# A change to a kernel

A Trainium2 kernel in raw Bass. Each change is traced through the code before it is run; then its result is given, and at the end why.

## The inputs

From the reference program:

~~~python
D_MODEL = 1024
BATCH = 1
SEQ = 256
DEPTH = 1
DEC_BATCH = 8
DEC_SEQ = 4
PAST_LEN = 2048
PAGE_SIZE = 128
ML_H = 4
ML_DK = 128
ML_DV = 128
ML_W = ML_H * ML_DV
MLSTM_CHUNK = 64
GD_H = 4
GD_DK = 128
GD_DV = 128
GD_W = GD_H * GD_DV
GD_CONV_CH = 2 * GD_H * GD_DK + GD_W
CONV_W = 4
GDN_CHUNK = 64
XA_H = 4
XA_DH = 128
XA_W = XA_H * XA_DH
MEM_LEN = 256
N_GROUPS = 4
EXPERTS_PER_GROUP = 4
N_EXPERTS = N_GROUPS * EXPERTS_PER_GROUP
TOP_K_IN_GROUP = 2
D_EXPERT = 512
EPS = 1e-6
IN_SIZES = (ML_H * ML_DK, ML_H * ML_DK, ML_W, ML_H, ML_H, ML_W,
            GD_CONV_CH, GD_H, GD_H, GD_W,
            XA_W,
            D_MODEL, D_MODEL, D_MODEL)
N_IN = sum(IN_SIZES)
kernel_name = 'hybrid_mlstm_gdn_memxattn_hmoe_step'
~~~

## The kernel

This version passes the check below. Parts that the changes do not touch are left out, as marked.

~~~python
from contextlib import ExitStack
import numpy as np
import concourse.bass as bass
from concourse import mybir
F32 = mybir.dt.float32
I32 = mybir.dt.int32
ALU = mybir.AluOpType
ACT = mybir.ActivationFunctionType
AX = mybir.AxisListType
D = 1024
KD = D // 128
SEQ, NB, DS = 256, 8, 4
NS = NB * DS
T = SEQ + NS
TILES = [(0, 128), (128, 128), (SEQ, NS)]
H, DH = 4, 128
# ... lines 17 to 25 left out
G, EG = 4, 4
E = G * EG
SLOTS = 64
EPS = 1e-6
NEG = -1e30
RING, UNIT = 6, 4096
RING0 = 4
NSCRAP = 40
ARENA, SMALL = 19056, 1620
# ... lines 35 to 45 left out
C_ID, C_NEGP, C_NEGS, C_LVL = 0, 128, 256, 288
# ... lines 47 to 52 left out
C_N = C_FIRST + 3 * EG
C_RST = C_N
# ... lines 55 to 61 stand in the diff
    t[:, C_ID:C_ID + 128] = s == l
    t[:, C_NEGP:C_NEGP + 128] = np.where((s // L == l // L) & (s <= l), 0, NEG)
    t[:NS, C_NEGS:C_NEGS + NS] = np.where((s // DS == l // DS) & (s <= l), 0, NEG)[:NS, :NS]
# ... lines 65 to 78 left out
def bc(ap, *shape):
    return ap.to_broadcast(list(shape))
def build(nc, a, out):
# ... lines 82 to 87 left out
    cst = sb("cst", 128, C_N)
# ... lines 89 to 92 left out
    arena = sb("arena", 128, ARENA)
    flag = ctx.enter_context(nc.sbuf_tensor("flag", [1, 1], I32))
    PS = ctx.enter_context(nc.psum_tensor("PS", [128, 8, 512], F32))
    ident = cst[:, C_ID:C_ID + 128]
# ... lines 97 to 107 left out
    def place(start, *shape):
        n = int(np.prod(shape[1:]))
        assert start + n <= ARENA, (start, shape)
        v = arena[0:shape[0], start:start + n]
        if len(shape) == 3:
            v = v.rearrange("p (a b) -> p a b", b=shape[2])
# ... lines 114 to 123 stand in the diff
    gffn = tiny(128, KD)
    bias4 = tiny(H, 5)
    brb = tiny(128, 20)
# ... lines 127 to 132 left out
    rst = tiny(128, 3)
# ... lines 134 to 136 left out
    full = [sem(f"full{b}") for b in range(8)]
    free = [sem(f"free{b}") for b in range(8)]
    ring_full = [sem(f"ring_full{s}") for s in range(RING + 2)]
    uses, count = {}, [0] * 8
    def filled(name):
        b, n = uses[name]
        return full[b], n + 1
    def bank_of(name):
        return PS[:, uses[name][0], :]
    def freed(name):
        return free[uses[name][0]]
# ... lines 148 to 157 left out
    S = {}
    def sg(name):
        if name not in S:
            S[name] = sem(name)
        return S[name]
    def taken(name):
        b, n = uses[name]
        return free[b], n + 1
# ... lines 166 to 225 left out
    mixT, p = place(p, 128, KD, T)
# ... lines 227 to 266 left out
    vnb[1], q = spare(q, NS, NB, DH)
    x2, p = place(ARENA - 3 * D, 128, 3, D)
    sid = ctx.enter_context(nc.sbuf_tensor("sid", [128, 6], mybir.dt.uint32))
# ... lines 270 to 276 stand in the diff
    assert p <= PAIRS_AT
    xg1, p = place(PAIRS_AT + 2 * UNIT, 128, D)
    assert p <= ARENA - 3 * D
    xg = [xg0, xg1]
    gat = ring[:, 0:2, :].rearrange("p a b -> p (a b)")[:, 0:6 * D].rearrange("p (t k n) -> p t k n", t=3, k=2)
    gfin = hT[:, :, :].rearrange("p a b -> p (a b)")[:, 0:D]
    outp = [hT[:, :, :].rearrange("p a b -> p (a b)")[:, D:2 * D],
# ... lines 284 to 289 stand in the diff
    slot0, rank2, past, sidf, w_in_pass = (route[:, 12 * E + 8 * j:12 * E + 8 * j + 6] for j in range(5))
    ea = route[:, 256:768].rearrange("p (a b) -> p a b", a=2)
    LG = tiny(128, 3, 20)
# ... lines 293 to 301 left out
    wr = tiny(128, KD, 20)
# ... lines 303 to 340 left out
    def unit_ready(name):
        n = unit_no[name]
# ... lines 343 to 360 stand in the diff
                   for s_ in range(8)]
    def pair_no(kind, e, g):
        return 6 * g + G_PAIRS.index(("gu", e) if kind in "gu" else ("d", e // 2))
    def gslot(kind, e, g):
        return PAIR_SLOTS[pair_no(kind, e, g) % NPAIR] + ((kind == "u") if kind in "gu" else e % 2)
    def gunits(s_):
        if s_ < RING:
            return ring[:, s_:s_ + 2, :]
        return arena[:, PAIRS_AT:PAIRS_AT + 2 * UNIT].rearrange("p (a b) -> p a b", a=2)
# ... lines 370 to 375 stand in the diff
        return ring_full[s_], p * (16 * 6 * G // NPAIR) + 16 * (before + pair_no(kind, e, g) // NPAIR + 1)
# ... lines 377 to 379 left out
    def gfilled(kind, j, p, g):
        b, n = g_order(kind, j, p, g)
        return full[b], n + 1
    def gtaken(kind, j, p, g):
        b, n = g_order(kind, j, p, g)
        return free[b], n
    def moved(kind, j, p, g):
        b, n = g_order(kind, j, p, g)
        return free[b], n + 1
    def gbank(kind, j):
        return PS[:, g_uses[(kind, j)][0], :]
    def gfull(kind, j):
        return full[g_uses[(kind, j)][0]]
    def gfree(kind, j):
        return free[g_uses[(kind, j)][0]]
# ... lines 395 to 400 left out
    def _(pe):
        def use(name, b):
            uses[name] = (b, count[b])
            if count[b]:
                pe.wait_ge(free[b], count[b])
            count[b] += 1
            return PS[:, b, :]
        def turn_rows(j, banks):
            n = NS if j == 2 else 128
            for hf, b in enumerate(banks):
                o = use(("xT", j, hf), b)
                for c in range(4):
                    ins = pe.transpose(o[:, c * n:(c + 1) * n],
                                       xin[0:n, j, 512 * hf + 128 * c:512 * hf + 128 * c + 128],
                                       ident[0:n, 0:n])
                ins.then_inc(full[b], 1)
# ... lines 417 to 423 stand in the diff
        turn_rows(4, (2, 3))
        def samples(o, src, chunks, w, done):
# ... lines 426 to 430 left out
        def project(name, src, tiles, banks):
            pe.wait_ge(*unit_ready(name))
            for t, b in zip(tiles, banks):
                t0, n = TILES[t]
                o = use((name, t), b)
                if t == 2:
                    samples(o, src, KD, lambda k: unit(name)[:, 512 * k:512 * k + 512], full[b])
                    continue
                for k in range(KD):
                    ins = pe.matmul(o[0:n, :], src[:, k, t0:t0 + n], unit(name)[:, 512 * k:512 * k + 512],
                                    start=(k == 0), stop=(k == KD - 1))
                ins.then_inc(full[b], 1)
            unit_last[name] = (name, tiles[-1])
# ... lines 444 to 459 left out
        for hf in range(2):
# ... lines 461 to 531 left out
        for t, (t0, n) in enumerate(TILES):
# ... lines 533 to 632 left out
        for t, (t0, n) in enumerate(TILES):
# ... lines 634 to 743 left out
        for t, (t0, n) in enumerate(TILES):
# ... lines 745 to 881 left out
        def turn_mixed(t, hf):
            pe.wait_ge(sg("mixed"), 3 * hf + t + 1)
            t0, n = TILES[t]
            o = use(("mixT", t, hf), hf)
            if t == 2:
                pe.transpose(o[:, 0:128], mixs[:, hf, :], ident).then_inc(full[hf], 1)
                return
            for c in range(4):
                ins = pe.transpose(o[:, c * n:(c + 1) * n],
                                   mixed[0:n, t, 512 * hf + 128 * c:512 * hf + 128 * c + 128],
                                   ident[0:n, 0:n])
            ins.then_inc(full[hf], 1)
        for nn in range(2):
            for t in range(3):
                for x in ((0, 1, 2) if nn else (2,)) if t < 2 else (3,):
# ... lines 897 to 936 stand in the diff
        o = use("rank", 2)
        for t, (t0, n) in enumerate(TILES):
            for u in range(t + 1):
                ins = pe.matmul(o[0:n, E * t:E * t + E],
                                cst[0:n, C_TRI:C_TRI + n] if u == t else ones[:, 0:n],
                                msk[0:TILES[u][1], u, :], start=(u == 0), stop=(u == t))
# ... lines 943 to 949 stand in the diff
            pe.wait_ge(sg(f"xg{pr_}"), 16 * (4 * p + (g + 1)))
            for hf in range(2):
                pe.wait_ge(*gtaken("xT", 2 * pr_ + hf, p, g))
                o = gbank("xT", 2 * pr_ + hf)
                for c in range(4):
                    ins = pe.transpose(o[:, 128 * c:128 * c + 128],
                                       xg[pr_][:, 512 * hf + 128 * c:512 * hf + 128 * c + 128], ident)
                ins.then_inc(gfull("xT", 2 * pr_ + hf), 1)
        def group(p, g):
# ... lines 959 to 1004 stand in the diff
        most = pe.value_load(flag[0:1, 0:1], min_val=0, max_val=T)
        with pe.If(most > SLOTS):
# ... lines 1007 to 1010 left out
    def _(sp):
        def load_unit(n, name, src):
            sp.dma_start(unit(name).rearrange("p (c n) -> p c n", c=src.shape[1]), src) \
                .then_inc(ring_full[n % RING0], 16)
        sp.dma_start(ident, a["table"][:, C_ID:C_ID + 128]).then_inc(sg("id_in"), 16)
        for j in (3, 4):
# ... lines 1017 to 1023 stand in the diff
                     a["state_mlstm_n"][0].rearrange("b h k -> (b h) k")).then_inc(sg("vrow_in"), 16)
        for k in range(0, KD, 2):
            sp.dma_start(unit("kvK")[:, 512 * k:512 * k + 1024].rearrange("p (c n) -> p c n", c=2),
                         units[0][1][:, k:k + 2, :]).then_inc(ring_full[0] if k == 6 else sg(f"kvK{k // 2}"), 16)
        for j, (t0, n) in enumerate(TILES):
            x = a["x_prompt"][0, t0:t0 + n, :] if j < 2 else a["x_sample"].rearrange("b s d -> (b s) d")
            sp.dma_start(xin[0:n, j, :], x).then_inc(sg(f"xin{j}"), 16)
        load_unit(1, *units[1])
        sp.dma_start(cst[:, C_NEGP:C_N], a["table"][:, C_NEGP:C_N]).then_inc(sg("cst_in"), 16)
# ... lines 1033 to 1037 left out
        for n, (name, src) in enumerate(units[2:], 2):
# ... lines 1039 to 1049 left out
        def load_pairs(p):
            first = isinstance(p, int)
            for q in range(6 * G):
# ... lines 1053 to 1055 left out
                if q >= NPAIR:
                    sp.wait_ge(*last_reader(q - NPAIR, p))
                elif not first:
                    sp.wait_ge(*last_reader(q - NPAIR + 6 * G, p - 1))
                elif s_ == 4:
# ... lines 1061 to 1067 stand in the diff
                for kd_, ex in ((("g", e), ("u", e)) if kind == "gu" else (("d", 2 * e), ("d", 2 * e + 1))):
                    w = a[{"g": "w_exp_gate", "u": "w_exp_up", "d": "w_exp_down"}[kd_]][0, EG * g + ex]
                    if kd_ == "d":
# ... lines 1071 to 1078 stand in the diff
        with sp.If(most > SLOTS):
# ... lines 1080 to 1088 stand in the diff
    def _(pool):
        small_in = sg("small_in")
        for dst, src in ((bias4[:, 0:1], a["b_igate"][0]), (bias4[:, 1:2], a["b_fgate"][0]),
                         (bias4[:, 2:3], a["dt_bias"][0]), (bias4[:, 3:4], a["a_log"][0])):
            pool.dma_start(dst, src.rearrange("(n a) -> n a", a=1)).then_inc(small_in, 16)
        pool.dma_start(brb[:, 0:G], a["b_router_group"][0].partition_broadcast(128)).then_inc(small_in, 16)
        pool.dma_start(brb[:, G:20], a["b_router_expert"][0].partition_broadcast(128)).then_inc(small_in, 16)
        pool.dma_start(rset, a["table"][0:H, C_RST:C_RST + T]).then_inc(small_in, 16)
        pool.dma_start(m0, a["state_mlstm_m"][0].rearrange("b h -> h b"), allow_slow_non_contiguous=True) \
            .then_inc(small_in, 16)
        pool.dma_start(gffn, a["norm_ffn"][0].rearrange("(p c) -> p c", c=KD)).then_inc(small_in, 16)
# ... lines 1100 to 1105 left out
        for m in range(2):
            pool.wait_ge(*taken(("kvK", m)))
            pool.dma_start(out["mem_k"][0, 0, 128 * m:128 * m + 128].rearrange("m h d -> m (h d)"),
                           memk[:, m, :]).then_inc(sg("memk_out"), 16)
# ... lines 1110 to 1118 stand in the diff
                        allow_slow_non_contiguous=True) \
# ... lines 1120 to 1167 left out
        pool.wait_ge(*filled(("hbT", 2)))
# ... lines 1169 to 1175 stand in the diff
            if not isinstance(p, int):
                pool.wait_ge(sg("tick"), POOL_TICKS * (p - 1) + (ticks[0] + 1))
                pool.tensor_tensor(tick, ident[0:1, 0:1], ident[0:1, 0:1], ALU.mult).then_inc(sg("tick"), 1)
                ticks[0] += 1
        def scatter_rows():
            for t, (t0, n) in enumerate(TILES):
                for k in range(2):
                    pool.indirect_dma_start(xrows, bass.IndirectOffsetOnAxis(sid[0:n, 2 * t + k:2 * t + k + 1], 0),
# ... lines 1184 to 1206 stand in the diff
            for pr_ in range(2):
# ... lines 1208 to 1220 stand in the diff
        pool.wait_ge(sg("sid"), 1)
        scatter_rows()
        for g in range(G):
            slots_group(0, g)
# ... lines 1225 to 1240 left out
    def _(act):
        def run(o, i, f, **kw):
            return act.activation(o, i, f, **kw)
# ... lines 1244 to 1254 left out
        def copy_out(name, o, i, scale=1.0, wait=True):
# ... lines 1256 to 1258 left out
        def rows_out(name, t, o, scale, f=ACT.Copy, done=None):
# ... lines 1260 to 1262 left out
            else:
                for c in range(4):
                    ins = run(o[0:NS, t, 128 * c:128 * c + 128], bank_of((name, t))[NS * c:NS * c + NS, 0:128], f,
                              scale=scale)
# ... lines 1267 to 1271 left out
        for hf in range(2):
# ... lines 1273 to 1279 left out
        run(ROW_E, ROW_E, ACT.Ln, bias=1.0).then_inc(sg("rowL"), 1)
        for t, (t0, n) in enumerate(TILES):
            rows_out("q", t, q_t, 1.0)
        for t, (t0, n) in enumerate(TILES):
            rows_out("k", t, k_t, QSCALE)
        act.wait_ge(sg("rowX"), 1)
        run(STK_EN, ROW_M, ACT.Exp, scale=-1.0)
# ... lines 1287 to 1291 left out
        for t, (t0, n) in enumerate(TILES):
# ... lines 1293 to 1302 left out
        for t, (t0, n) in enumerate(TILES):
# ... lines 1304 to 1353 left out
        for t, (t0, n) in enumerate(TILES):
# ... lines 1355 to 1360 left out
        for t, (t0, n) in enumerate(TILES):
# ... lines 1362 to 1414 left out
        for t, (t0, n) in enumerate(TILES):
# ... lines 1416 to 1463 left out
            run(hs4[0:n, 7, :], hs4[0:n, 6, :], ACT.Exp, scale=-0.5).then_inc(sg("gs_r"), 1)
# ... lines 1465 to 1467 left out
        for nn in range(2):
# ... lines 1469 to 1473 left out
        def rms_x2(t, n, where):
            astep(run(where[0:n, :], x2[0:n, t, :], ACT.Square, accum_out=rst[0:n, t:t + 1]))
# ... lines 1476 to 1484 stand in the diff
        run(rt1[:, 5, :], rt1[:, 4, :], ACT.Exp).then_inc(sg("top_r"), 1)
# ... lines 1486 to 1507 stand in the diff
        most = act.value_load(flag[0:1, 0:1], min_val=0, max_val=T)
        with act.If(most > SLOTS):
            with act.Fori(1, PASSES) as p:
# ... lines 1511 to 1519 stand in the diff
        cp = dve.tensor_copy
        marks = [0]
        def mark(sem_, n=1):
            marks[0] = (marks[0] + 1) % NSCRAP
            dve.memset(scrap[:, marks[0]:marks[0] + 1], 0.0).then_inc(sem_, n)
        dve.wait_ge(*filled("vec"))
        cp(vecT, bank_of("vec")[:, 0:NV]).then_inc(freed("vec"), 1)
        dve.wait_ge(*taken("vec"))
        for j in (3, 4, 0, 1, 2):
# ... lines 1529 to 1533 left out
            for hf in range(2):
                g0 = (V_MEM if j > 2 else V_MIX) + 4 * hf
                dst = memT[:, 4 * hf:4 * hf + 4, 128 * (j - 3):128 * (j - 2)] if j > 2 else \
# ... lines 1537 to 1584 left out
        for t, (t0, n) in enumerate(TILES):
# ... lines 1586 to 1601 left out
        for t, (t0, n) in enumerate(TILES):
# ... lines 1603 to 1611 left out
        for t, (t0, n) in enumerate(TILES):
            for j, name in enumerate(("cols", "dec")):
                src = bank_of(name)[0:n, 128 * t:128 * t + 128].rearrange("p (q f) -> p q f", f=32)[:, :, 0:H]
# ... lines 1615 to 1618 left out
        for t, (t0, n) in enumerate(TILES):
# ... lines 1620 to 1644 left out
        for t, (t0, n) in enumerate(TILES):
# ... lines 1646 to 1756 left out
        def silu(g):
# ... lines 1758 to 1815 left out
        def merge_out(j, nn, t):
# ... lines 1817 to 1822 left out
            dst = mx if j == 0 else s
# ... lines 1824 to 1841 left out
        for t, (t0, n) in enumerate(TILES):
# ... lines 1843 to 1963 left out
            ts(brT[1][:, :, t0:t0 + n], bank_of(("hbT", t))[:, 0:H * n].rearrange("p (h l) -> p h l", h=H),
               vecT[:, V_GD:V_GD + 1], 0.5, ALU.mult, ALU.mult).then_inc(freed(("hbT", t)), 1)
        while parts_done[0] < len(PARTS):
            part()
        def mixed_out(t, hf):
            t0, n = TILES[t]
            dve.wait_ge(*filled(("mixT", t, hf)))
            ts(mixT[:, 4 * hf:4 * hf + 4, t0:t0 + n],
               bank_of(("mixT", t, hf))[:, 0:4 * n].rearrange("p (c l) -> p c l", c=4),
               0.5, None, ALU.mult).then_inc(freed(("mixT", t, hf)), 1)
        for nn in range(2):
            for t in range(3):
                merge_out(1, nn, t)
                mark(sg("mixed"))
# ... lines 1978 to 2015 stand in the diff
        flat = lambda x: x.rearrange("p t e -> p (t e)")
        w4 = lambda x: bc(x.unsqueeze(2), 128, 3, 4)
# ... lines 2018 to 2023 left out
        tt(rtmp, LG[:, :, 0:G], w4(rt1[:, 0, :]), ALU.subtract).then_inc(sg("lge"), 1)
# ... lines 2025 to 2061 left out
        for t, (t0, n) in enumerate(TILES):
# ... lines 2063 to 2076 left out
        dstep(tt(rt1[:, 6, :], rt1[:, 6, :], rt1[:, 3, :], ALU.mult))
# ... lines 2078 to 2093 stand in the diff
                dve.wait_ge(*gfilled("xT", j, p, g))
                tt(hg[:, 4 * hf:4 * hf + 4, 128 * pr_:128 * pr_ + 128], gbank("xT", j).rearrange("p (c l) -> p c l", c=4),
                   bc(gffn[:, 4 * hf:4 * hf + 4].unsqueeze(2), 128, 4, 128), ALU.mult).then_inc(gfree("xT", j), 1)
        def group(p, g):
            it = 4 * p + g
# ... lines 2099 to 2119 stand in the diff
        dve.wait_ge(sg("flag"), 1)
        most = dve.value_load(flag[0:1, 0:1], min_val=0, max_val=T)
        with dve.If(most > SLOTS):
            with dve.Fori(1, PASSES) as p:
                done = [0]
                def pass_step(ins):
# ... lines 2126 to 2132 stand in the diff
                pass_weights(pass_step)
# ... lines 2134 to 2145 stand in the diff
         ("C_p", (1, 1, H, DH, DH)), ("n_p", (1, 1, H, DH)), ("m_p", (1, 1, H)), ("S_p", (1, 1, H, DH, DH)),
# ... lines 2147 to 2165 left out
~~~

## The check

Each version is built for the chip and then run in the instruction-level simulator with its race detector on. The run must end, and the outputs must be finite and agree with the reference within bounds. A version can fail by a data race, a semaphore race, a deadlock, NaN or inf, wrong values, a read of memory that it has not written, or a refusal by the build. The simulator fills memory that was never written with NaN and refuses most reads of bytes that still belong to an earlier tile.

## Change 1, to the kernel above

~~~diff
--- before.py
+++ after.py
@@ -55,7 +55,7 @@
 C_Z = C_RST + T
 C_ALL = C_Z + D
 NONE = 4096.0
-PASS_STEPS, POOL_TICKS = 13, 18
+PASS_STEPS, POOL_TICKS = 13, 15
 def constants():
     t = np.zeros((128, C_ALL), np.float32)
     s, l = np.arange(128)[:, None], np.arange(128)[None, :]
@@ -114,10 +114,11 @@
         if len(shape) == 4:
             v = v.rearrange("p (a b c) -> p a b c", b=shape[2], c=shape[3])
         return v, start + n
-    NV = 2 * KD + H + 1 + NB * H
+    NV = 3 * KD + H + 1 + NB * H
     vecT = tiny(128, NV)
     tailT = tiny(128, NCT, HIST * (NB + 1))
-    V_MIX, V_MEM, V_ML, V_GD, V_N0 = 0, KD, 2 * KD, 2 * KD + H, 2 * KD + H + 1
+    V_MIX, V_MEM, V_ML, V_GD, V_FFN = 0, KD, 2 * KD, 2 * KD + H, 2 * KD + H + 1
+    V_N0 = V_FFN + KD
     cwT = tiny(128, NCT, NB * HIST + CW)
     ss = tiny(128, 5)
     rstd = tiny(128, 5)
@@ -270,7 +271,7 @@
     xrows = nc.dram_tensor("moe_in", (E * SLOTS, D), F32, kind="Internal").ap()
     zrows = nc.dram_tensor("moe_out", (E * SLOTS, D), F32, kind="Internal").ap()
     h2p, p = place(0, 128, 3, D)
-    h2T, p = place(p, 128, KD, T)
+    x2T, p = place(p, 128, KD, T)
     PAIRS_AT = 3 * D + 4 * SLOTS * KD + D
     hg, p = place(3 * D, 128, KD, 4 * SLOTS)
     xg0, p = place(p, 128, D)
@@ -284,6 +285,9 @@
             brT[2][:, :, :].rearrange("p a b -> p (a b)")[:, 0:D]]
     actb = brT[0][:, :, :].rearrange("p a b -> p (a b)")[:, 512:1024].rearrange("p (a b) -> p a b", a=2)
     actT = [brT[0][:, :, :].rearrange("p a b -> p (a b)")[:, 256 * j:256 * j + 256] for j in range(2)]
+    actT += [cst[:, C_LVL + 256 * j:C_LVL + 256 * j + 256] for j in range(2)]
+    OUT_ORDER = ((0, 0), (0, 1), (2, 0), (2, 1), (1, 0), (1, 1))
+    LAST_ORDER = (2, 0, 1)
     route = brT[1][:, :, :].rearrange("p a b -> p (a b)")
     sel = route[:, 0:6 * E].rearrange("p (t k e) -> p t k e", t=3, k=2)
     prod = route[:, 6 * E:12 * E].rearrange("p (t k e) -> p t k e", t=3, k=2)
@@ -343,18 +347,15 @@
         return ring_full[n % RING0], 16 * (n // RING0 + 1)
     def unit(name):
         return ring[:, unit_no[name] % RING0, :]
-    GROUP = []
-    for pr_ in range(2):
-        e0, e1 = 2 * pr_, 2 * pr_ + 1
-        GROUP += [("xT", 2 * pr_, (5, 7)[pr_]), ("xT", 2 * pr_ + 1, (6, 5)[pr_])]
-        GROUP += [("gu", e0, 0), ("gu", e1, 1), ("aT", e0, 2), ("aT", e1, 2)]
-        GROUP += [("dn", 2 * pr_, 3), ("dn", 2 * pr_ + 1, 4)]
+    GROUP = [("xT", j, (5, 6, 7, 5)[j]) for j in range(4)] + [("gu", e, e % 2) for e in range(4)]
+    GROUP += [("aT", e, 2) for e in range(4)] + [("dn", j, 3 + j % 2) for j in range(4)]
     g_uses, g_count = {}, [0] * 8
     for kind, j, b in GROUP:
         g_uses[(kind, j)] = (b, g_count[b])
         g_count[b] += 1
     g_base = [0] * 8
-    G_PAIRS = [("gu", 0), ("gu", 1), ("d", 0), ("gu", 2), ("gu", 3), ("d", 1)]
+    G_PAIRS = [("gu", 0), ("gu", 1), ("gu", 2), ("gu", 3), ("d", 0), ("d", 1)]
+    Z_SIGNALS = (16 * G, 16 * G + 16)
     PAIR_SLOTS = [4, 2, 6, 0]
     NPAIR = len(PAIR_SLOTS)
     slot_before = [max((n for n in range(NU) if n % RING0 == s_), default=-1) if s_ < RING0 else -1
@@ -370,6 +371,11 @@
     def gunit(kind, e, g):
         s_ = gslot(kind, e, g)
         return ring[:, s_, :] if s_ < RING else arena[:, PAIRS_AT + (s_ - RING) * UNIT:PAIRS_AT + (s_ - RING + 1) * UNIT]
+    def pair_rows(rows, pr_, g):
+        r = SLOTS * (EG * g + 2 * pr_)
+        return rows[r:r + 2 * SLOTS, :]
+    def z_written(pr_, p, g):
+        return sg(f"z_out{pr_}"), Z_SIGNALS[pr_] * p + 16 * g
     def gready(kind, e, p, g):
         s_ = gslot(kind, e, g)
         before = slot_before[s_] // RING0 + 1
@@ -417,7 +423,7 @@
         pe.wait_ge(sg("id_in"), 16)
         pe.wait_ge(sg("xin3"), 16)
         turn_rows(3, (0, 1))
-        pe.wait_ge(sg("vrow_in"), 16 * 5)
+        pe.wait_ge(sg("vrow_in"), 16 * 6)
         o = use("vec", 6)
         pe.transpose(o[:, 0:NV], vrow, ident[0:NV, 0:NV]).then_inc(full[6], 1)
         pe.wait_ge(sg("xin4"), 16)
@@ -897,40 +903,50 @@
                     merge_part(1, nn, t, x)
                 if nn == 1:
                     turn_mixed(t, 0)
-        for t in range(3):
-            turn_mixed(t, 1)
-        for t in range(3):
+        def project_out(t, nn):
             pe.wait_ge(*taken(("mixT", t, 0)))
             pe.wait_ge(*taken(("mixT", t, 1)))
-            for nn in range(2):
-                project(("out", nn), mixT, (t,), (2 + (2 * t + nn) % 4,))
-        def turn_h2(t):
+            project(("out", nn), mixT, (t,), (2 + OUT_ORDER.index((t, nn)) % 4,))
+        def turn_x2(t, hf):
             t0, n = TILES[t]
-            pe.wait_ge(sg("h2p"), t + 1)
-            for hf in range(2):
-                o = use(("h2T", t, hf), 6 + hf)
-                for c in range(4):
-                    ins = pe.transpose(o[:, c * n:(c + 1) * n],
-                                       h2p[0:n, t, 512 * hf + 128 * c:512 * hf + 128 * c + 128],
-                                       ident[0:n, 0:n])
-                ins.then_inc(full[6 + hf], 1)
+            pe.wait_ge(*taken((("out", hf), t)))
+            o = use(("x2T", t, hf), 6 + hf)
+            for c in range(4):
+                ins = pe.transpose(o[:, c * n:(c + 1) * n], x2[0:n, t, 512 * hf + 128 * c:512 * hf + 128 * c + 128],
+                                   ident[0:n, 0:n])
+            ins.then_inc(full[6 + hf], 1)
+        def logits(t):
+            t0, n = TILES[t]
+            for k in range(KD):
+                if k % 4 == 0:
+                    pe.wait_ge(*taken(("x2T", t, k // 4)))
+                ins = pe.matmul(lg[0:n, 20 * t:20 * t + 20], x2T[:, k, t0:t0 + n], wr[:, k, :],
+                                start=(k == 0), stop=(k == KD - 1))
+            return ins
         def keep_busy(n):
+            pe.wait_ge(free[3], count[3])
             for _ in range(n):
                 pe.matmul(PS[:, 3, :], ident, cst[:, 0:512], start=True, stop=True)
+        turn_mixed(0, 1)
+        project_out(0, 0)
+        turn_mixed(1, 1)
+        turn_mixed(2, 1)
+        project_out(0, 1)
+        project_out(2, 0)
+        project_out(2, 1)
+        turn_x2(0, 0)
+        turn_x2(0, 1)
+        project_out(1, 0)
+        turn_x2(2, 0)
+        turn_x2(2, 1)
         pe.wait_ge(sg("wr_in"), 32)
         lg = use("lg", 1)
-        turn_h2(0)
-        pe.wait_ge(free[3], count[3])
-        keep_busy(4)
-        for t, (t0, n) in enumerate(TILES):
-            if t < 2:
-                turn_h2(t + 1)
-            pe.wait_ge(*taken(("h2T", t, 0)))
-            pe.wait_ge(*taken(("h2T", t, 1)))
-            for k in range(KD):
-                ins = pe.matmul(lg[0:n, 20 * t:20 * t + 20], h2T[:, k, t0:t0 + n], wr[:, k, :],
-                                start=(k == 0), stop=(k == KD - 1))
-        ins.then_inc(full[1], 1)
+        logits(0)
+        project_out(1, 1)
+        turn_x2(1, 0)
+        logits(2)
+        turn_x2(1, 1)
+        logits(1).then_inc(full[1], 1)
         keep_busy(4)
         pe.wait_ge(sg("msk"), 1)
         pe.wait_ge(sg("ones"), 1)
@@ -943,7 +959,7 @@
         for u, (t0, n) in enumerate(TILES):
             ins = pe.matmul(o[0:1, 3 * E:4 * E], ones[0:n, 0:1], msk[0:n, u, :], start=(u == 0), stop=(u == 2))
         ins.then_inc(full[2], 1)
-        keep_busy(12)
+        keep_busy(15)
         for b in range(8):
             g_base[b] = count[b]
         def turn_slots(pr_, p, g):
@@ -959,46 +975,59 @@
             if g == 0:
                 turn_slots(0, p, 0)
                 turn_slots(1, p, 0)
-            for pr_ in range(2):
-                for e in (2 * pr_, 2 * pr_ + 1):
-                    pe.wait_ge(*gready("g", e, p, g))
-                    pe.wait_ge(*gready("u", e, p, g))
-                    pe.wait_ge(*gtaken("gu", e, p, g))
-                    o = gbank("gu", e)
-                    w = gunits(gslot("g", e, g))
-                    for k in range(KD):
-                        if e % 2 == 0 and k % 4 == 0:
-                            pe.wait_ge(*moved("xT", 2 * pr_ + k // 4, p, g))
-                        for hf in range(2):
-                            ins = pe.matmul(o[64 * hf:64 * hf + 64, :], hg[:, k, 64 * e:64 * e + 64],
-                                            w[:, :, 512 * k + 256 * hf:512 * k + 256 * hf + 256],
-                                            start=(k == 0), stop=(k == KD - 1))
-                    ins.then_inc(gfull("gu", e), 1)
-                if g < G - 1:
-                    turn_slots(pr_, p, g + 1)
-                for e in (2 * pr_, 2 * pr_ + 1):
-                    pe.wait_ge(sg("act"), (4 * p + g) * 4 + (e + 1))
-                    pe.wait_ge(*gtaken("aT", e, p, g))
-                    o = gbank("aT", e)
-                    for c in range(2):
-                        ins = pe.transpose(o[:, 128 * c:128 * c + 128], actb[:, e % 2, 128 * c:128 * c + 128], ident)
-                    ins.then_inc(gfull("aT", e), 1)
-                for e in (2 * pr_, 2 * pr_ + 1):
-                    pe.wait_ge(*moved("aT", e, p, g))
-                for x in range(2):
-                    pe.wait_ge(*gready("d", 2 * pr_ + x, p, g))
-                for nn in range(2):
-                    pe.wait_ge(*gtaken("dn", 2 * pr_ + nn, p, g))
-                for nn in range(2):
-                    o = gbank("dn", 2 * pr_ + nn)
-                    for c in range(4):
-                        hf, cc = c // 2, c % 2
-                        for x in range(2):
-                            w = gunit("d", 2 * pr_ + x, g)[:, D * c + 512 * nn:D * c + 512 * nn + 512]
-                            ins = pe.matmul(o[64 * x:64 * x + 64, :],
-                                            actT[x][:, 128 * cc + 64 * hf:128 * cc + 64 * hf + 64], w,
-                                            start=(c == 0), stop=(c == 3))
-                    ins.then_inc(gfull("dn", 2 * pr_ + nn), 1)
+            for e in range(EG):
+                gate_up(e, p, g)
+                if e == 1 and g < G - 1:
+                    turn_slots(0, p, g + 1)
+                if e == 2:
+                    turn_act(0, p, g)
+                    turn_act(1, p, g)
+                if e == 3 and g < G - 1:
+                    turn_slots(1, p, g + 1)
+            turn_act(2, p, g)
+            down(0, p, g)
+            turn_act(3, p, g)
+            down(1, p, g)
+        def gate_up(e, p, g):
+            pe.wait_ge(*gready("g", e, p, g))
+            pe.wait_ge(*gready("u", e, p, g))
+            pe.wait_ge(*gtaken("gu", e, p, g))
+            o = gbank("gu", e)
+            w = gunits(gslot("g", e, g))
+            for k in range(KD):
+                if e % 2 == 0 and k % 4 == 0:
+                    pe.wait_ge(*moved("xT", e + k // 4, p, g))
+                for hf in range(2):
+                    ins = pe.matmul(o[64 * hf:64 * hf + 64, :], hg[:, k, 64 * e:64 * e + 64],
+                                    w[:, :, 512 * k + 256 * hf:512 * k + 256 * hf + 256],
+                                    start=(k == 0), stop=(k == KD - 1))
+            ins.then_inc(gfull("gu", e), 1)
+        def turn_act(e, p, g):
+            pe.wait_ge(sg("act"), (4 * p + g) * 4 + (e + 1))
+            pe.wait_ge(*gtaken("aT", e, p, g))
+            o = gbank("aT", e)
+            for c in range(2):
+                ins = pe.transpose(o[:, 128 * c:128 * c + 128], actb[:, e % 2, 128 * c:128 * c + 128], ident)
+            ins.then_inc(gfull("aT", e), 1)
+        def down(pr_, p, g):
+            for e in (2 * pr_, 2 * pr_ + 1):
+                pe.wait_ge(*moved("aT", e, p, g))
+            for nn in range(2):
+                if (g, pr_, nn) == (G - 1, 1, 0):
+                    pe.wait_ge(sg("d_half"), 32 * (p + 1))
+                else:
+                    for x in range(2):
+                        pe.wait_ge(*gready("d", 2 * pr_ + x, p, g))
+                pe.wait_ge(*gtaken("dn", 2 * pr_ + nn, p, g))
+                o = gbank("dn", 2 * pr_ + nn)
+                for c in range(4):
+                    hf, cc = c // 2, c % 2
+                    for x in range(2):
+                        w = gunit("d", 2 * pr_ + x, g)[:, D * c + 512 * nn:D * c + 512 * nn + 512]
+                        ins = pe.matmul(o[64 * x:64 * x + 64, :],
+                                        actT[2 * pr_ + x][:, 128 * cc + 64 * hf:128 * cc + 64 * hf + 64], w,
+                                        start=(c == 0), stop=(c == 3))
+                ins.then_inc(gfull("dn", 2 * pr_ + nn), 1)
         for g in range(G):
             group(0, g)
         pe.wait_ge(sg("flag"), 1)
@@ -1017,7 +1046,7 @@
             sp.dma_start(xin[:, j, :], a["mem_prompt"][0, 128 * (j - 3):128 * (j - 2), :]).then_inc(sg(f"xin{j}"), 16)
         r = 0
         for x, n in ((a["norm_mix"][0], KD), (a["mem_norm"][0], KD), (a["mlstm_norm"][0], H),
-                     (a["gdn_norm"][0], 1)):
+                     (a["gdn_norm"][0], 1), (a["norm_ffn"][0], KD)):
             sp.dma_start(vrow[r:r + n, :], x.rearrange("(r c) -> r c", c=128)).then_inc(sg("vrow_in"), 16)
             r += n
         sp.dma_start(vrow[r:r + NB * H, :],
@@ -1061,7 +1090,7 @@
                     sp.wait_ge(*filled(("hbT", 2)))
                     sp.wait_ge(sg("Ss_out"), 16 * H)
                 elif s_ == 6:
-                    sp.wait_ge(*filled((("out", 1), 2)))
+                    sp.wait_ge(*filled((("out", 1), 1)))
                 else:
                     for x in (s_, s_ + 1):
                         sp.wait_ge(*filled(unit_last[units[slot_before[x]][0]]))
@@ -1071,8 +1100,25 @@
                         src = w.rearrange("(c p) n -> p c n", p=128)
                     else:
                         src = w.rearrange("(p c) n -> p c n", p=128)
-                    sp.dma_start(gunit(kd_, ex, g).rearrange("p (c n) -> p c n", c=4 if kd_ == "d" else 8),
-                                 src).then_inc(ring_full[gslot(kd_, ex, g)], 16)
+                    dst = gunit(kd_, ex, g).rearrange("p (c n) -> p c n", c=4 if kd_ == "d" else 8)
+                    if q == 6 * G - 1:
+                        sp.dma_start(dst[:, :, 0:512], src[:, :, 0:512]).then_inc(sg("d_half"), 16)
+                    else:
+                        sp.dma_start(dst, src).then_inc(ring_full[gslot(kd_, ex, g)], 16)
+                if q == NPAIR - 1:
+                    sp.wait_ge(sg("x_out"), 96 * (p + 1))
+                    for pr_ in range(2):
+                        sp.dma_start(xg[pr_], pair_rows(xrows, pr_, 0)).then_inc(sg(f"xg{pr_}"), 16)
+                if q == 6 * G - 1:
+                    for ex in (2, 3):
+                        src = a["w_exp_down"][0, EG * g + ex].rearrange("(c p) n -> p c n", p=128)
+                        dst = gunit("d", ex, g).rearrange("p (c n) -> p c n", c=4)
+                        sp.dma_start(dst[:, :, 512:1024], src[:, :, 512:1024]) \
+                            .then_inc(ring_full[gslot("d", ex, g)], 16)
+            for nn in range(2):
+                sp.wait_ge(*moved("dn", 2 + nn, p, G - 1))
+                sp.dma_start(pair_rows(zrows, 1, G - 1)[:, 512 * nn:512 * nn + 512],
+                             outp[1][:, 512 * nn:512 * nn + 512]).then_inc(sg("z_out1"), 16)
         load_pairs(0)
         sp.wait_ge(sg("flag"), 1)
         most = sp.value_load(flag[0:1, 0:1], min_val=0, max_val=T)
@@ -1080,9 +1126,10 @@
             with sp.Fori(1, PASSES) as p:
                 sp.wait_ge(sg("added"), p)
                 load_pairs(p)
-        for t, (t0, n) in enumerate(TILES):
+        for i, t in enumerate(LAST_ORDER):
+            t0, n = TILES[t]
             y = out["y_prompt"][0, t0:t0 + n, :] if t < 2 else out["y_sample"].rearrange("b s d -> (b s) d")
-            sp.wait_ge(sg("y"), t + 1)
+            sp.wait_ge(sg("y"), i + 1)
             sp.dma_start(y, x2[0:n, t, :]).then_inc(sg("y_out"), 16)
         sp.wait_ge(sg("y_out"), 48)
     @block.gpsimd
@@ -1110,9 +1157,9 @@
             pool.wait_ge(*taken(("kvV", m)))
             pool.dma_start(out["mem_v"][0, 0, 128 * m:128 * m + 128].rearrange("m h d -> m (h d)"),
                            memv[:, m, :]).then_inc(sg("kv_out"), 16)
-        pool.dma_start(wr[:, :, 0:G], a["w_router_group"][0].rearrange("(p c) n -> p c n", c=KD)) \
+        pool.dma_start(wr[:, :, 0:G], a["w_router_group"][0].rearrange("(c p) n -> p c n", p=128)) \
             .then_inc(sg("wr_in"), 16)
-        pool.dma_start(wr[:, :, G:20], a["w_router_expert"][0].rearrange("(p c) n -> p c n", c=KD)) \
+        pool.dma_start(wr[:, :, G:20], a["w_router_expert"][0].rearrange("(c p) n -> p c n", p=128)) \
             .then_inc(sg("wr_in"), 16)
         pool.wait_ge(sg("rows"), 1)
         pool.dma_start(out["m_p"][0].rearrange("b h -> h b"), ROW_M[:, SEQ - 1:SEQ],
@@ -1169,7 +1216,7 @@
         for t, (t0, n) in enumerate(TILES):
             x = a["x_prompt"][0, t0:t0 + n, :] if t < 2 else a["x_sample"].rearrange("b s d -> (b s) d")
             pool.dma_start(x2[0:n, t, :], x).then_inc(sg("x2_in"), 16)
-        pool.wait_ge(*filled((("out", 1), 2)))
+        pool.wait_ge(*filled((("out", 1), 1)))
         pool.dma_start(gfin, a["final_norm"].partition_broadcast(128)).then_inc(sg("gfin_in"), 16)
         ticks = [0]
         def waited(p):
@@ -1184,23 +1231,18 @@
                                             h2p[0:n, t, :], None, bounds_check=E * SLOTS - 1, oob_is_err=False) \
                         .then_inc(sg("x_out"), 16)
         def gather_rows(signal):
-            for t, (t0, n) in enumerate(TILES):
+            for t in LAST_ORDER:
+                n = TILES[t][1]
                 for k in range(2):
                     pool.indirect_dma_start(gat[0:n, t, k, :], None, zrows,
                                             bass.IndirectOffsetOnAxis(sid[0:n, 2 * t + k:2 * t + k + 1], 0),
                                             bounds_check=E * SLOTS - 1, oob_is_err=False) \
                         .then_inc(sg(f"{signal}{t}"), 16)
-        def pair_rows(rows, pr_, g):
-            r = SLOTS * (EG * g + 2 * pr_)
-            return rows[r:r + 2 * SLOTS, :]
         def read_slots(pr_, p, g):
             waited(p)
             pool.dma_start(xg[pr_], pair_rows(xrows, pr_, g)).then_inc(sg(f"xg{pr_}"), 16)
         def slots_group(p, g):
             if g == 0:
-                pool.wait_ge(sg("x_out"), 96 * (p + 1))
-                read_slots(0, p, 0)
-                read_slots(1, p, 0)
                 for pr_ in range(2):
                     pool.wait_ge(*gfilled("xT", 2 * pr_ + 1, p, 0))
                     read_slots(pr_, p, 1)
@@ -1208,13 +1250,16 @@
                 if g + 2 < G:
                     pool.wait_ge(*gfilled("xT", 2 * pr_ + 1, p, g + 1))
                     read_slots(pr_, p, g + 2)
+            for pr_ in range(2):
+                if (g, pr_) == (G - 1, 1):
+                    continue
                 for nn in range(2):
                     pool.wait_ge(*moved("dn", 2 * pr_ + nn, p, g))
                 waited(p)
                 pool.dma_start(pair_rows(zrows, pr_, g), outp[pr_]).then_inc(sg(f"z_out{pr_}"), 16)
             if g == G - 1:
                 for pr_ in range(2):
-                    pool.wait_ge(sg(f"z_out{pr_}"), 16 * G * (p + 1))
+                    pool.wait_ge(sg(f"z_out{pr_}"), Z_SIGNALS[pr_] * (p + 1))
                 waited(p)
         pool.memset(tick, 0.0).then_inc(sg("tick"), 1)
         pool.wait_ge(sg("zeroed"), 32)
@@ -1476,9 +1521,14 @@
             astep(run(rst[0:n, t:t + 1], rst[0:n, t:t + 1], ACT.Ln, scale=1.0 / D, bias=EPS))
             run(rst[0:n, t:t + 1], rst[0:n, t:t + 1], ACT.Exp, scale=-0.5).then_inc(sg("rst"), 1)
         act.preload_act_table_set("natural_log_exp_and_others")
-        for t, (t0, n) in enumerate(TILES):
-            act.wait_ge(sg("x2"), t + 1)
+        for i, t in enumerate((0, 2, 1)):
+            n = TILES[t][1]
+            for nn in range(2):
+                act.wait_ge(*taken((("out", nn), t)))
             rms_x2(t, n, outp[0])
+            act.wait_ge(sg("rst"), i + 1)
+            act.mul(h2p[0:n, t, :].rearrange("p (c f) -> p f c", c=KD), x2[0:n, t, :].rearrange("p (f c) -> p f c", c=KD),
+                    rst[0:n, t:t + 1]).then_inc(sg("h2p"), 1)
         act.wait_ge(sg("lge"), 1)
         run(rtmp, rtmp, ACT.Exp).then_inc(sg("lge_r"), 1)
         act.wait_ge(sg("top"), 1)
@@ -1486,22 +1536,29 @@
         act.preload_act_table_set("exp_and_others")
         def group(p, g):
             it = 4 * p + g
-            for pr_ in range(2):
-                for e in (2 * pr_, 2 * pr_ + 1):
-                    act.wait_ge(*gfilled("gu", e, p, g))
-                    act.wait_ge(sg("ea_free"), it * 4 + (e + 1))
-                    run(ea[:, e % 2, :], gbank("gu", e)[:, 0:256], ACT.Tanh, scale=0.5).then_inc(sg("ea"), 1)
-                for e in (2 * pr_, 2 * pr_ + 1):
-                    act.wait_ge(*gfilled("aT", e, p, g))
-                    if e >= 2:
-                        act.wait_ge(*gfilled("dn", 1, p, g))
-                    elif g or not isinstance(p, int):
-                        act.wait_ge(*gfilled("dn", 3, p, g - 1))
-                    run(actT[e % 2], gbank("aT", e)[:, 0:256], ACT.Copy).then_inc(gfree("aT", e), 1)
+            def half_sigmoid(e):
+                act.wait_ge(*gfilled("gu", e, p, g))
+                act.wait_ge(sg("ea_free"), it * 4 + (e + 1))
+                run(ea[:, e % 2, :], gbank("gu", e)[:, 0:256], ACT.Tanh, scale=0.5).then_inc(sg("ea"), 1)
+            def act_out(e):
+                act.wait_ge(*gfilled("aT", e, p, g))
+                if g or not isinstance(p, int):
+                    act.wait_ge(*gfilled("dn", 2 * (e // 2) + 1, p, g - 1))
+                run(actT[e], gbank("aT", e)[:, 0:256], ACT.Copy).then_inc(gfree("aT", e), 1)
+            def down_out(pr_):
                 act.wait_ge(*gfilled("dn", 2 * pr_, p, g))
                 if g or not isinstance(p, int):
-                    act.wait_ge(sg(f"z_out{pr_}"), it * 16)
+                    act.wait_ge(*z_written(pr_, p, g))
                 run(outp[pr_][:, 0:512], gbank("dn", 2 * pr_), ACT.Copy).then_inc(gfree("dn", 2 * pr_), 1)
+            for e in range(3):
+                half_sigmoid(e)
+            act_out(0)
+            act_out(1)
+            half_sigmoid(3)
+            act_out(2)
+            down_out(0)
+            act_out(3)
+            down_out(1)
         for g in range(G):
             group(0, g)
         act.wait_ge(sg("flag"), 1)
@@ -1511,9 +1568,9 @@
                 for g in range(G):
                     group(p, g)
         act.preload_act_table_set("natural_log_exp_and_others")
-        for t, (t0, n) in enumerate(TILES):
-            act.wait_ge(sg("x3"), t + 1)
-            rms_x2(t, n, xg[0])
+        for i, t in enumerate(LAST_ORDER):
+            act.wait_ge(sg("x3"), i + 1)
+            rms_x2(t, TILES[t][1], xg[0])
     @block.vector
     def _(dve):
         tt, ts, stt = dve.tensor_tensor, dve.tensor_scalar, dve.scalar_tensor_tensor
@@ -1978,38 +2035,40 @@
         for t in range(3):
             mixed_out(t, 1)
         dve.wait_ge(sg("x2_in"), 48)
-        def scale_x2(t):
-            n = TILES[t][1]
-            dve.wait_ge(sg("rst"), t + 1)
-            ts(h2p[0:n, t, :].rearrange("p (c f) -> p f c", c=KD), x2[0:n, t, :].rearrange("p (f c) -> p f c", c=KD),
-               rst[0:n, t:t + 1], None, ALU.mult).then_inc(sg("h2p"), 1)
-        for t, (t0, n) in enumerate(TILES):
-            for nn in range(2):
-                name = (("out", nn), t)
-                dve.wait_ge(*filled(name))
-                if t < 2:
-                    xx = x2[:, t, 512 * nn:512 * nn + 512]
-                    ins = tt(xx, xx, bank_of(name), ALU.add)
-                else:
-                    for c in range(4):
-                        xx = x2[0:NS, t, 512 * nn + 128 * c:512 * nn + 128 * c + 128]
-                        ins = tt(xx, xx, bank_of(name)[NS * c:NS * c + NS, 0:128], ALU.add)
-                ins.then_inc(freed(name), 1)
-            mark(sg("x2"))
-            if t:
-                scale_x2(t - 1)
-        scale_x2(2)
-        for t, (t0, n) in enumerate(TILES):
-            for hf in range(2):
-                dve.wait_ge(*filled(("h2T", t, hf)))
-                tt(h2T[:, 4 * hf:4 * hf + 4, t0:t0 + n],
-                   bank_of(("h2T", t, hf))[:, 0:4 * n].rearrange("p (c l) -> p c l", c=4),
-                   bc(gffn[:, 4 * hf:4 * hf + 4].unsqueeze(2), 128, 4, n), ALU.mult) \
-                    .then_inc(freed(("h2T", t, hf)), 1)
+        def add_out(t, nn):
+            name = (("out", nn), t)
+            dve.wait_ge(*filled(name))
+            if t < 2:
+                xx = x2[:, t, 512 * nn:512 * nn + 512]
+                ins = tt(xx, xx, bank_of(name), ALU.add)
+            else:
+                for c in range(4):
+                    xx = x2[0:NS, t, 512 * nn + 128 * c:512 * nn + 128 * c + 128]
+                    ins = tt(xx, xx, bank_of(name)[NS * c:NS * c + NS, 0:128], ALU.add)
+            ins.then_inc(freed(name), 1)
+        def x2T_out(t, hf):
+            t0, n = TILES[t]
+            dve.wait_ge(*filled(("x2T", t, hf)))
+            tt(x2T[:, 4 * hf:4 * hf + 4, t0:t0 + n],
+               bank_of(("x2T", t, hf))[:, 0:4 * n].rearrange("p (c l) -> p c l", c=4),
+               bc(vecT[:, V_FFN + 4 * hf:V_FFN + 4 * hf + 4].unsqueeze(2), 128, 4, n), ALU.mult) \
+                .then_inc(freed(("x2T", t, hf)), 1)
+        for t, nn in OUT_ORDER[0:4]:
+            add_out(t, nn)
+        x2T_out(0, 0)
+        x2T_out(0, 1)
+        add_out(1, 0)
+        x2T_out(2, 0)
+        x2T_out(2, 1)
         dstep(dve.memset(LG, 0.0))
+        add_out(1, 1)
+        x2T_out(1, 0)
+        x2T_out(1, 1)
+        dve.wait_ge(sg("rst"), 3)
         dve.wait_ge(*filled("lg"))
         for t, (t0, n) in enumerate(TILES):
-            ins = tt(LG[0:n, t, :], bank_of("lg")[0:n, 20 * t:20 * t + 20], brb[0:n, :], ALU.add)
+            ins = stt(LG[0:n, t, :], bank_of("lg")[0:n, 20 * t:20 * t + 20], rst[0:n, t:t + 1], brb[0:n, :],
+                      ALU.mult, ALU.add)
         ins.then_inc(freed("lg"), 1)
         dve.wait_ge(*taken("lg"))
         first = cst[:, C_FIRST:C_FIRST + 3 * EG]
@@ -2078,16 +2137,16 @@
         dstep(tt(rt1[:, 7, :], rt1[:, 6, :], rt1[:, 5, :], ALU.mult))
         pass_weights(dstep)
         mark(sg("ea_free"), 2)
-        def add_rows(signal, p, step):
-            for t, (t0, n) in enumerate(TILES):
-                dve.wait_ge(sg(f"{signal}{t}"), 32 * p)
-                xx = x2[0:n, t, :]
-                step(stt(xx, gat[0:n, t, 0, :], w_in_pass[0:n, 2 * t:2 * t + 1], xx, ALU.mult, ALU.add))
-                ins = stt(xx, gat[0:n, t, 1, :], w_in_pass[0:n, 2 * t + 1:2 * t + 2], xx, ALU.mult, ALU.add)
-                if signal == "last":
-                    ins.then_inc(sg("x3"), 1)
-                else:
-                    step(ins)
+        def add_rows(t, signal, p, step):
+            n = TILES[t][1]
+            dve.wait_ge(sg(f"{signal}{t}"), 32 * p)
+            xx = x2[0:n, t, :]
+            step(stt(xx, gat[0:n, t, 0, :], w_in_pass[0:n, 2 * t:2 * t + 1], xx, ALU.mult, ALU.add))
+            ins = stt(xx, gat[0:n, t, 1, :], w_in_pass[0:n, 2 * t + 1:2 * t + 2], xx, ALU.mult, ALU.add)
+            if signal == "last":
+                ins.then_inc(sg("x3"), 1)
+            else:
+                step(ins)
         def slots_out(pr_, p, g):
             for hf in range(2):
                 j = 2 * pr_ + hf
@@ -2099,21 +2158,23 @@
             if g == 0:
                 slots_out(0, p, 0)
                 slots_out(1, p, 0)
+            for e in range(EG):
+                ee, ab = ea[:, e % 2, :], actb[:, e % 2, :]
+                dve.wait_ge(sg("ea"), it * 4 + (e + 1))
+                stt(ee, ee, 1.0, gbank("gu", e)[:, 0:256], ALU.add, ALU.mult).then_inc(sg("silu"), 1)
+                dve.wait_ge(sg("silu"), it * 4 + (e + 1))
+                if e >= 2:
+                    dve.wait_ge(*gfilled("aT", e - 2, p, g))
+                stt(ab, ee, 0.5, gbank("gu", e)[:, 256:512], ALU.mult, ALU.mult).then_inc(sg("act"), 1)
+                dve.wait_ge(sg("act"), it * 4 + (e + 1))
+                mark(gfree("gu", e), 1)
+                mark(sg("ea_free"), 1)
+                if e % 2 and g < G - 1:
+                    slots_out(e // 2, p, g + 1)
             for pr_ in range(2):
-                for e in (2 * pr_, 2 * pr_ + 1):
-                    ee, ab = ea[:, e % 2, :], actb[:, e % 2, :]
-                    dve.wait_ge(sg("ea"), it * 4 + (e + 1))
-                    stt(ee, ee, 1.0, gbank("gu", e)[:, 0:256], ALU.add, ALU.mult).then_inc(sg("silu"), 1)
-                    dve.wait_ge(sg("silu"), it * 4 + (e + 1))
-                    stt(ab, ee, 0.5, gbank("gu", e)[:, 256:512], ALU.mult, ALU.mult).then_inc(sg("act"), 1)
-                    dve.wait_ge(sg("act"), it * 4 + (e + 1))
-                    mark(gfree("gu", e), 1)
-                    mark(sg("ea_free"), 1)
-                if g < G - 1:
-                    slots_out(pr_, p, g + 1)
                 dve.wait_ge(*gfilled("dn", 2 * pr_ + 1, p, g))
                 if g or not isinstance(p, int):
-                    dve.wait_ge(sg(f"z_out{pr_}"), it * 16)
+                    dve.wait_ge(*z_written(pr_, p, g))
                 cp(outp[pr_][:, 512:1024], gbank("dn", 2 * pr_ + 1)).then_inc(gfree("dn", 2 * pr_ + 1), 1)
         for g in range(G):
             group(0, g)
@@ -2126,7 +2187,8 @@
                     done[0] += 1
                     ins.then_inc(sg("pass_step"), 1)
                     dve.wait_ge(sg("pass_step"), PASS_STEPS * (p - 1) + done[0])
-                add_rows("gat", p, pass_step)
+                for t in LAST_ORDER:
+                    add_rows(t, "gat", p, pass_step)
                 mark(sg("added"), 1)
                 pass_step(ts(rank2, rank2, -float(SLOTS), None, ALU.add))
                 slot_ids(p, pass_step)
@@ -2134,12 +2196,18 @@
                 assert done[0] == PASS_STEPS
                 for g in range(G):
                     group(p, g)
-        add_rows("last", 1, dstep)
-        dve.wait_ge(sg("gfin_in"), 16)
-        for t, (t0, n) in enumerate(TILES):
-            dve.wait_ge(sg("rst"), 4 + t)
+        def final_norm(t):
+            n = TILES[t][1]
+            dve.wait_ge(sg("rst"), 4 + LAST_ORDER.index(t))
             stt(x2[0:n, t, :], x2[0:n, t, :], rst[0:n, t:t + 1], gfin[0:n, :], ALU.mult, ALU.mult) \
                 .then_inc(sg("y"), 1)
+        add_rows(2, "last", 1, dstep)
+        add_rows(0, "last", 1, dstep)
+        dve.wait_ge(sg("gfin_in"), 16)
+        final_norm(2)
+        add_rows(1, "last", 1, dstep)
+        final_norm(0)
+        final_norm(1)
     ctx.close()
 _OUTS = [("y_prompt", (1, SEQ, D)), ("y_sample", (NB, DS, D)),
          ("mem_k", (1, 1, MEM, H, DH)), ("mem_v", (1, 1, MEM, H, DH)),
~~~

### Trace

1. The hunks, in order.
 - POOL_TICKS goes 18 to 15. NV grows by KD, and V_FFN is added with V_N0 after it.
 - h2T becomes x2T. actT gains two tiles in cst at C_LVL. OUT_ORDER and LAST_ORDER are new.
 - GROUP and G_PAIRS are reordered. Z_SIGNALS and z_written are new, pair_rows is moved out of the Pool block, and vrow_in is now 16*6.
 - PE: out projection, x2 transposes and logits are interleaved; group is split into gate_up, turn_act and down.
 - SP: a norm_ffn row, a split last down pair on d_half, the first xg reads, and the last z write.
 - Pool: wr layout, gathers in LAST_ORDER, fewer reads and writes. ACT: h2p scaling and a new group order.
 - DVE: add_out, x2T_out, logits scaled by rst, a new group order, and an interleaved final norm.

2. Vector rows. NV = 24+4+1+32 = 61, under 128 partitions. V_FFN = 21, V_N0 = 29. SP's rows run 8, 8, 4, 1, 8 and then 32 of n, so r = 29 at the n load. There are six DMAs, matching 16*6. `cp(vecT, bank_of("vec")[:, 0:NV])` copies 61 columns. The allocation of vrow is on left-out lines. The tiny budget of 1620 takes 8 more columns; the total cannot be formed.

3. Column layout. The x2T transpose takes x2 columns 128c to 128c+127, so partition p of chunk c is feature 128c+p. wr is now "(c p) n -> p c n", and vecT[:, V_FFN+c] holds norm_ffn[128c+p]. These agree. In the experts, h2p is permuted by ACT with "p (f c) -> p f c" into "p (c f) -> p f c", so h2p chunk c at f holds feature 8f+c, and gffn is "(p c)". This is the same permutation as before.

4. Logits. x2·g·W times rst plus brb equals the normalised form, and rst is waited at 3. DVE waits filled("lg"), signalled by logits(1), the last matmul. Does start=True at t=2 clear tile 0's results in the bank? It clears bits, not data, and each column block is complete before the next starts.

5. PE banks. OUT_ORDER gives banks 2,3,4,5,2,3 for (0,0),(0,1),(2,0),(2,1),(1,0),(1,1). project calls follow that order, so the counts line up. x2T uses 6 and 7 three times: (0), (2), (1). Each use waits for the previous free. DVE order is 00,01,20,21, x2T0, out(1,0), x2T2, out(1,1), x2T1. PE order is x2T0, out(1,0), x2T2, logits0, out(1,1), x2T(1,0), logits2, x2T(1,1), logits1. No reverse dependency appears. turn_x2(1,0) waits for taken out(1,0), and since it reads columns 0 to 511 of x2, that half is sufficient. lg takes bank 1, last used by mixT hf=1.
 The turn_mixed order for hf=1 is 0,1,2, and between them project_out(0,0) waits mixT(0,0) and (0,1), the second of which DVE empties in mixed_out(0,1). turn_mixed(1,1) uses bank 1 after that. Whether the first half runs earlier is unchanged.
 unit_last for ("out", nn) becomes tile 1. Slot readers waiting on filled(unit_last) therefore wait the last projection. ("out",0) last is tile 1 at bank 4+... index 4, bank 2, issued after (2,0). Good.

6. x2 accesses. ACT reads x2 after taken for both halves. Its Square output goes to outp[0], in hT. Is rst written by Exp and read by mul in order? `act.wait_ge(sg("rst"), i + 1)` closes it. Tile order 0,2,1 reaches rst 3. Final rst is 4+index, matching ACT's LAST_ORDER. h2p readers wait on a left-out scatter line, presumably h2p≥3, which the three increments still supply. h2p at arena 0 formerly followed mixT readers indirectly. mixT and unseen older data may lie at arena 0. ACT's h2p(0) write occurs after out(0,*) only, while projections of tile 2 and tile 1 may still run.

7. Does h2p overlap mixT? Formerly DVE wrote h2p for tile 0 after waiting filled(out,1) of tile 1, with tile 2's projection still possibly reading mixT. x2T is at 3072 to 3072+8*288 = 5376. mixT is `place(p, 128, KD, T)` at an unseen p. h2p tile 0 was previously written while mixT's tile 2 was unread, so h2p tile 0 does not overlap mixT's tile 2 in a race-free version. x2T was formerly written after all out fills; now x2T_out(0,0) is written while project_out(1,0) and (1,1) still read mixT. If mixT overlapped 3072 to 5376 this would race. The deciding placement is on left-out lines. The ring is separate.

8. actT[2], actT[3]: cst columns C_LVL = 288 to 799. C_LVL constants sit there; where C_TRI and C_FIRST sit is unseen, and so is C_N. Writes occur in the expert groups. keep_busy reads cst[:, 0:512], and is issued on PE before; turn_act(2) follows it on PE, and ACT waits its fill, so keep_busy is finished. Is C_FIRST or C_TRI reused later? DVE's `first` and C_TRI are routing uses, before the groups. The pass loop uses rank2, slot_ids and pass_weights; slot_ids may read constants from cst. The columns between 288 and C_N are printed nowhere. DVE's reads precede act signals, so ordering closes for the first pass. Later passes depend on slot_ids.

9. Group banks. xT 5,6,7,5; gu 0,1,0,1; aT all 2; dn 3,4,3,4. PE order per group: gu0, gu1, xT0,xT1 (next), gu2, aT0, aT1, gu3, xT2,xT3 (next), aT2, dn0,dn1, aT3, dn2,dn3. xT for group 0 is turned in order 0..3; bank 5 is shared by j=0 and j=3, alternately. In order.
 actb: act(2) overwrites actb[0] after aT0 fills; turn_act(0) is after gate_up(2), which needs gu0 freed. ACT: tanh 0,1,2 then act_out(0). tanh(2) needs ea_free: 2 initial plus e=0's mark, total 3. Fine. aT1 needs bank 2 freed by act_out(0), after tanh(2), whose gu2 precedes turn_act(0). gate_up(3) needs gu1 free, given by DVE e=1. DVE e=2 waits aT0 filled, then mark. tanh(3) needs gu3, which follows turn_act(1). turn_act(2) needs act 3. DVE e=3 waits aT1. down(0), then aT3 needs bank 2 freed by act_out(2), which precedes down_out(0). No cycle. Next group's actb[0] write at e=0 needs aT2 of the previous group: DVE waited dn3, which follows aT3.

10. hg. slots_out(0, g+1) runs on DVE after e=1 but must follow gu1's reads: DVE's ea wait implies gu1 filled. PE turned xT before gate_up(2), fine. slots_out(1) after e=3, fine. xT2 and xT3 for g+1 need bank 7 and then bank 5.

11. Weight slots. Pair q uses PAIR_SLOTS[q%4]; six pairs per group, q=23 is last, slot 23%4=3, s_=0. SP for q waits last_reader(q-4), whose definition is left out. If it was keyed on kind, dn of pair readers still are the last. For q=23, d pair 1, both halves load: d_half 32 per pass from two DMAs, then ring_full gets two 16s, preserving one increment per unit. down(1) nn=0 waits d_half; nn=1 waits gready. The first DMA's 512 columns match 512*nn for nn=0. 
 SP after q=3 waits x_out 96, then reads xg. x_out comes from Pool, whose scatter needs nothing beyond SP's earlier loads. Are xg0 and xg1 free? xg0 begins 3072+2048 = 5120, so it overlaps x2T's last chunk (5120 to 5376). The x2T reads are logits on PE; x_out follows msk from lg, closed. xg1 sits past the pair; s_==6 pair waits out(1,1) fill.

12. Does slot 6 overlap x2T or h2p? PAIRS_AT = 3072+2048+1024 = 6144, beyond 5376. The s_=6 wait for the last projection covers mixT there, suggesting mixT is located at or beyond 6144. Slot 6 is p index 2, and the wait on the last out projection exists because mixT lies in that region: 2304 columns in 6144 to 14336. That partly answers step 7, since h2p and x2T lie below.

13. Loop index on SP: `sp.wait_ge(sg("x_out"), 96 * (p + 1))` works for registers. In later passes, xg0's old reads are finished before "added". Race for gpsimd's ticks: waited is called 18 times before: 8 reads, 8 writes, 1 end, 1 in the loop perhaps. Now removed: two reads and one write, giving 15. This matches.
 SP must wait xT fills before overwriting xg: "added" follows everything. xg0 is scratch for the final rms only.

14. z_out. z_out0 gets 4 signals, 64 per pass; z_out1 gets 3+2 = 80. z_written(1,p,g) = 80p+16g; g=3 needs 48, right. On p≥1, g=0: 80p, all writes. The SP z writes wait moved dn 2 and 3 of the last group; the nn=1 half begins after both. Mixed issuers Pool and SP on z_out1: the SP writes follow moved dn2 at g=3, and ACT's copy there waited z_out1 = 48, so the third Pool write is complete. Intermediate 64 is never waited. Similarly xg sem: SP then Pool, ordered by the xT fill. "xg1" wait values 16*(4p+g+1) remain four per pass.
 gather after z waits: Pool waits both totals.

15. Final part. x3 index: DVE emits 2,0,1; ACT waits i+1 and reads that tile. final_norm(2) waits rst 4 and writes x2 tile 2; y increments 2,0,1, matching SP. gat tile signals are keyed by t. xg[0] Square scratch is overwritten back to back on ACT; outputs unread, as before. add_rows "gat" needs 3*2 pass steps unchanged, 13 preserved. ACT preload and dead writes to outp[0]: hT was read by projections earlier; gfin is another part.
 First rms on ACT now starts when out(0) is taken, whereas hT's readers ended before the out projections.

16. keep_busy now waits free[3], count[3] on every call: (1,1) is emptied by DVE independently. It writes bank 3, and the group's dn0 takes bank 3 on the same PE queue. No reader. keep_busy(4) follows logits(1). Fine.

17. Forecast. The counts all balance. The riskiest new accesses are x2T written while mixT is still projected, pointed to as disjoint by the s_==6 wait, and actT[2:4] over cst, whose later-pass readers are unseen. The Trainium skill states matmuls complete in program order, which supports the filled waits. Nothing printed fails, so a pass is expected.

Verdict before the run: it passes the check (chance of passing: 71 in 100).

### Result

The version failed with a data race.

~~~text
RaceCondition: Single-core race (core 0)
READ(arena) without proper synchronization with prior op WRITE(arena) which is Activation instruction #260, but this READ is only synchronized with Activation instructions through #259. The current op is SDMA packets on SWDGE queue 0 (qPoolDynamic) engines 0,1,2,3,4,5,6,7,8,9,10,11,12,13,14,15 (#63 on engine 0).
Prior Instruction I-5365 : ACT Activation wait:S[rst]>=3 out=[dt.float32@arena_set+1024:[[19056, 128], [1, 128], [128, 8]]] in=[dt.float32@arena_set+17008:[[19056, 128], [1, 1024]], 0, dt.float32@small_set+1049:[[1620, 128], [1, 1]], 0] func=ActivationFunctionType.Identity  update:S[h2p]++1
Current Instruction I-4567 :  PL DMACopy out=[dt.float32@moe_in_set:[[1024, 1024], [1, 1024]]] in=[dt.float32@arena_set+1024:[[19056, 128], [1, 1024]], dt.uint32@sid_set+2:[[6, 128], [1, 1]], R[Pool_val_1023_4565]] queue=qPoolDynamic mode=Copy oob_is_err=False cce_op=AluOpType.bypass single_packet=False ant_dge_precooked=False  update:S[x_out]+=16
~~~

## Why change 1 failed

Another version passed the same check. Against the failing version:

~~~diff
--- before.py
+++ after.py
@@ -355,7 +355,7 @@
         g_count[b] += 1
     g_base = [0] * 8
     G_PAIRS = [("gu", 0), ("gu", 1), ("gu", 2), ("gu", 3), ("d", 0), ("d", 1)]
-    Z_SIGNALS = (16 * G, 16 * G + 16)
+    Z_SIGNALS = (16 * G, 16 * (G - 1))
     PAIR_SLOTS = [4, 2, 6, 0]
     NPAIR = len(PAIR_SLOTS)
     slot_before = [max((n for n in range(NU) if n % RING0 == s_), default=-1) if s_ < RING0 else -1
@@ -963,7 +963,7 @@
         for b in range(8):
             g_base[b] = count[b]
         def turn_slots(pr_, p, g):
-            pe.wait_ge(sg(f"xg{pr_}"), 16 * (4 * p + (g + 1)))
+            pe.wait_ge(*((sg(f"xg{pr_}"), 16 * (3 * p + g)) if g else (sg(f"xf{pr_}"), 16 * (p + 1))))
             for hf in range(2):
                 pe.wait_ge(*gtaken("xT", 2 * pr_ + hf, p, g))
                 o = gbank("xT", 2 * pr_ + hf)
@@ -1108,7 +1108,7 @@
                 if q == NPAIR - 1:
                     sp.wait_ge(sg("x_out"), 96 * (p + 1))
                     for pr_ in range(2):
-                        sp.dma_start(xg[pr_], pair_rows(xrows, pr_, 0)).then_inc(sg(f"xg{pr_}"), 16)
+                        sp.dma_start(xg[pr_], pair_rows(xrows, pr_, 0)).then_inc(sg(f"xf{pr_}"), 16)
                 if q == 6 * G - 1:
                     for ex in (2, 3):
                         src = a["w_exp_down"][0, EG * g + ex].rearrange("(c p) n -> p c n", p=128)
@@ -1118,7 +1118,7 @@
             for nn in range(2):
                 sp.wait_ge(*moved("dn", 2 + nn, p, G - 1))
                 sp.dma_start(pair_rows(zrows, 1, G - 1)[:, 512 * nn:512 * nn + 512],
-                             outp[1][:, 512 * nn:512 * nn + 512]).then_inc(sg("z_out1"), 16)
+                             outp[1][:, 512 * nn:512 * nn + 512]).then_inc(sg("z_last"), 16)
         load_pairs(0)
         sp.wait_ge(sg("flag"), 1)
         most = sp.value_load(flag[0:1, 0:1], min_val=0, max_val=T)
@@ -1260,9 +1260,11 @@
             if g == G - 1:
                 for pr_ in range(2):
                     pool.wait_ge(sg(f"z_out{pr_}"), Z_SIGNALS[pr_] * (p + 1))
+                pool.wait_ge(sg("z_last"), 32 * (p + 1))
                 waited(p)
         pool.memset(tick, 0.0).then_inc(sg("tick"), 1)
         pool.wait_ge(sg("zeroed"), 32)
+        pool.wait_ge(sg("h2p"), 3)
         pool.wait_ge(sg("sid"), 1)
         scatter_rows()
         for g in range(G):
~~~

The ACT loop now writes h2p: `act.mul(h2p[0:n, t, :]...).then_inc(sg("h2p"), 1)`. Pool issues the scatter that reads it after only `pool.wait_ge(sg("zeroed"), 32)` and `pool.wait_ge(sg("sid"), 1)`.

The message names output arena+1024, which is h2p tile 1, the last in the order 0, 2, 1. Its input 17008 is 19056 - 3072 + 1024, x2 tile 1. The reader uses sid column 2, also t = 1.

DVE's `dve.wait_ge(sg("rst"), 3)` is met by the Exp before that mul, so the sid chain covers ACT only through #259. The later ACT answers (`lge_r`, `top_r`) evidently do not feed sid; those lines are not all printed, so that part is likely.

Before the change DVE wrote h2p itself, and PE's `pe.wait_ge(sg("h2p"), t + 1)` stood ahead of the logits and hence of sid. Both went.

`pool.wait_ge(sg("h2p"), 3)` before `scatter_rows()` orders all three writes before the reads, a real cure. The `z_last` wait in that hunk is not needed for this message.

The Trainium skill's overview says engines synchronise only through semaphores, so a chip could scatter stale rows. The routing work in between probably makes that rare; it was not run on a chip.

The trace in hindsight. Step 6 failed. It said readers of h2p "wait on a left-out scatter line, presumably h2p≥3". The lines are printed: `pool.wait_ge(sg("sid"), 1)` directly followed by `scatter_rows()`, whose printed body reads `h2p[0:n, t, :]` with no wait. After the change no printed line waits on `sg("h2p")` at all; the only one, in `turn_h2`, stands among the removed lines. Following sid back through the logits reaches `rst` 3, one ACT instruction short of the last mul.

Step 11 repeated the gap by saying of Pool that its "scatter needs nothing beyond SP's earlier loads"; it needs h2p complete. Step 17's "The counts all balance" ignored that h2p's three increments had no waiter.

Step 13's count does hold: 6 reads, 7 writes, the end and one presumed in the loop give 15. Step 12's span 6144 to 14336 for mixT was inference from a wait, not a printed placement.

To carry over. When a change moves a buffer's writer to another engine, list every reader, including DMAs, and require a wait that covers the write itself; a semaphore raised by the instruction just before it does not. A semaphore still incremented but no longer waited on is the sign.
